# A change to a kernel

A Trainium2 kernel in Tile. Each change is traced through the code before it is run; then its result is given, and at the end why.

## The inputs

From the reference program:

~~~python
D_MODEL = 1024
BATCH = 1
SEQ = 1024
DEPTH = 1
ATTN_HEADS = 8
ATTN_HEAD_DIM = 64
ATTN_WIDTH = ATTN_HEADS * ATTN_HEAD_DIM
DILATED_PATTERNS = ((128, 1), (512, 4), (2048, 16))
ATTN_BLOCK = 128
N_BUCKETS = 32
MAX_DISTANCE = 2048
NEG_INF = -1e30
HGRN_HEADS = 8
HGRN_KEY_DIM = 128
HGRN_VAL_DIM = 128
HGRN_FDIM = HGRN_HEADS * HGRN_KEY_DIM
HGRN_WIDTH = HGRN_HEADS * HGRN_VAL_DIM
HGRN_CHUNK = 64
IN_WIDTH = 4 * ATTN_WIDTH + 2 * HGRN_FDIM + 2 * HGRN_WIDTH + 2 * D_MODEL
EPS = 1e-6
kernel_name = "hybrid_dilated_attn_hgrn2_gated_merge"
_drawn_inputs = setup_inputs
def setup_inputs(seed: int = 0) -> dict:
    key = jax.random.key(seed)
    ks = jax.random.split(key, 13)
    D = D_MODEL
    nrm = lambda k, shape, fan_in: jax.random.normal(k, shape, jnp.float32) * fan_in ** -0.5
    return {
        "x": jax.random.normal(ks[0], (BATCH, SEQ, D), jnp.float32),
        "c": jax.random.normal(ks[1], (BATCH, D), jnp.float32),
        "w_ada": nrm(ks[2], (DEPTH, D, 3 * D), D),
        "b_ada": 0.02 * jax.random.normal(ks[3], (DEPTH, 3 * D), jnp.float32),
        "norm_g": 1.0 + 0.05 * jax.random.normal(ks[4], (DEPTH, D), jnp.float32),
        "w_in": nrm(ks[5], (DEPTH, D, IN_WIDTH), D),
        "hgrn_onorm_g": 1.0 + 0.05 * jax.random.normal(ks[6], (DEPTH, HGRN_VAL_DIM), jnp.float32),
        "w_branch_a": nrm(ks[7], (DEPTH, ATTN_WIDTH, D), ATTN_WIDTH),
        "w_branch_b": nrm(ks[8], (DEPTH, HGRN_WIDTH, D), HGRN_WIDTH),
        "w_out": nrm(ks[9], (DEPTH, D, D), D),
        "rel_bias": 0.5 * jax.random.normal(ks[10], (N_BUCKETS, ATTN_HEADS), jnp.float32),
        "hgrn_lb": 0.5 * jax.random.normal(ks[11], (DEPTH + 1, HGRN_FDIM), jnp.float32),
        "final_g": 1.0 + 0.05 * jax.random.normal(ks[12], (D,), jnp.float32),
    }
def setup_inputs(seed=0):
    import zlib
    import numpy as np
    out = dict(_drawn_inputs(seed))
    spreads = {}
    factors = {'b_ada': 3.341, 'norm_g': 2.793, 'hgrn_onorm_g': 3.719, 'hgrn_lb': 5.468}
    for name, (base, spread) in spreads.items():
        noise = np.random.default_rng([zlib.crc32(name.encode()), seed]).standard_normal(out[name].shape)
        drawn = base * np.exp(spread * noise) if base else spread * noise
        out[name] = __import__('jax').numpy.asarray(drawn.astype(out[name].dtype))
    for name, factor in factors.items():
        out[name] = (out[name] * factor).astype(out[name].dtype)
    return out
~~~

## The kernel

This version passes the check below. Parts that the changes do not touch are left out, as marked.

~~~python
import math
from contextlib import ExitStack
import numpy as np
import concourse.bass as bass
import concourse.tile as tile
from concourse import mybir
from concourse._compat import with_exitstack
F32 = mybir.dt.float32
F32R = mybir.dt.float32r
BF16 = mybir.dt.bfloat16
I32 = mybir.dt.int32
AF = mybir.ActivationFunctionType
# ... lines 13 to 15 left out
P = 128
S = 1024
D = 1024
# ... lines 19 to 22 left out
NHB = 8
# ... lines 24 to 29 left out
LEVELS = (1, 2, 4, 8, 16)
C_C, C_G, C_B, C_LB, C_ON, C_W = 0, 8, 16, 40, 56, 64
K_ID, K_M, K_W = 0, 128, 128 + 32 * 6
def _consts():
# ... lines 34 to 48 left out
    for h in LEVELS:
        masks.append(((p // h) % 2 == 0) & (t // h == p // h + 1))
# ... lines 51 to 59 left out
class Stream:
# ... lines 61 to 66 left out
    def piece(self, load):
        self.pieces.append(load)
        self.dead.append(False)
# ... lines 70 to 73 left out
    def issue(self):
        while len(self.tiles) < len(self.pieces):
            n = len(self.tiles)
            if n >= 2 * RAW0 and self.more is None:
# ... lines 78 to 82 left out
            self.tiles.append(self.pieces[n](n))
    def add(self, prep, run):
        self.steps.append((prep, run))
# ... lines 86 to 96 left out
    def after(self, products, f):
        self.later.append([products, f])
    def run_later(self, everything=False):
        due = []
        for item in self.later:
            item[0] -= 1
            if item[0] <= 0 or everything:
                due.append(item)
# ... lines 105 to 107 left out
    def ahead(self, at, steps=AHEAD):
        self.issue()
        while self.prepped < min(len(self.steps), at + 1 + steps):
# ... lines 111 to 113 left out
    def step(self):
        if self.cur is None:
# ... lines 116 to 126 left out
    def need(self, key):
        while self.at < self.keys[key]:
            if not self.step():
                break
    def finish(self):
        self.catch_up()
        while self.step():
            pass
        while self.later:
            self.run_later(True)
class Filler:
    def __init__(self, stream):
        self.stream, self.owed, self.rate, self.limit = stream, 0.0, 1.0, 0
    def __call__(self, amount):
        self.owed += amount * self.rate
        while self.owed >= 1 and self.stream.at < self.limit:
# ... lines 143 to 145 left out
def hybrid_layer(ctx: ExitStack, tc: tile.TileContext, x, w_ada, b_ada, w_in, w_branch_a, w_branch_b, w_out,
# ... lines 147 to 150 left out
    wpool = ctx.enter_context(tc.tile_pool(name="wpool", bufs=4))
    dram = ctx.enter_context(tc.tile_pool(name="dram", bufs=1, space=DRAM))
    hctx = ctx.enter_context(ExitStack())
    hpool = hctx.enter_context(tc.tile_pool(name="hpool", bufs=1))
    ctx.enter_context(tc.tile_pool(name="edge", bufs=1, side="right")).tile([P, 8], F32, name="edge")
# ... lines 156 to 167 left out
    def add_blocks(pool, *names):
        for n in names:
            X[n] = tuple(pool.tile([P, 4, 512], F32R, name=f"{n}{p}") for p in "hl")
    add_blocks(hpool, "b11", "t1")
    toep_d = dram.tile([NH, TOEP], F32, name="toep_d")
    d8 = lambda name, n=8: dram.tile([n, P, S], F32, name=name)
# ... lines 174 to 186 left out
    def banks():
        order.append(order.pop(0))
# ... lines 189 to 195 left out
    def split(src):
        hi = wpool.tile([P, 4, P], F32R, name="w_hi")
        lo = wpool.tile([P, 4, P], F32R, name="w_lo")
        nc.scalar.copy(hi, src)
# ... lines 200 to 212 left out
    def add_pair(src, col_a, col_b, ev_a, ev_b, key=None):
# ... lines 214 to 217 left out
        def tt(out_, a, b_, op):
            nc.vector.tensor_tensor(out_, a, b_, op)
        def prep_s1():
            s.append(wpool.tile([P, 4, P], F32, name="w_s", bufs=1))
# ... lines 222 to 242 left out
        def product(which, x, start, end):
            def run(parts):
                hi, lo = parts
                if which not in b:
                    b[which] = bank(c["tags"]["ABC".index(which)])
                xh, xl = X[x]
                for k in range(4):
                    mm3(b[which], hi[:, k], lo[:, k], xh[:, k], xl[:, k], start and k == 0, k == 3, not start)
                    if k < 3:
                        yield
                end()
            return run
        def first(parts):
# ... lines 256 to 258 left out
            return product("A", "b11", True, keep("A", "p1"))(parts)
        def keep(which, name):
            def end():
                c[name] = ctile()
                nc.scalar.copy(c[name], b[which])
            return end
# ... lines 265 to 270 left out
        stream.add(prep_s1, product("C", "t1", True, keep("C", "p5")))
        stream.catch_up()
        stream.add(prep_s2, product("A", "t2", False, keep("A", "u2")))
        stream.add(prep_s4, product("C", "b22", False, result("C", "u2", ev_a, 1)))
        stream.add(prep_12, product("B", "b21", True, result("B", "p1", ev_a, 0)))
        stream.add(prep_s3, product("A", "t3", False, result("A", "p5", ev_b, 1)))
        stream.put_off(prep_22, product("A", "t4", False, lambda: ev_b(b["A"], 0, True)), key)
    def add_unit(src, col, rhs, ev, key=None, n=2, pre=None, alloc=None):
# ... lines 279 to 281 left out
        def add_half(kh):
# ... lines 283 to 288 left out
            def run(parts):
                hi, lo = parts
                for th in range(2):
                    if th not in b:
                        b[th] = alloc() if alloc else bank(banks())
                    for k in range(4):
                        xh, xl = rhs(kh, th, k)
                        mm3(b[th], hi[:, k], lo[:, k], xh, xl, kh == 0 and k == 0, kh == n - 1 and k == 3)
                        if k < 3:
                            yield
                    if kh == n - 1:
                        ev(b[th], th, True)
                    if th == 0:
                        yield
# ... lines 303 to 312 left out
    def as_ct(src, psum):
# ... lines 314 to 316 left out
        nc.scalar.copy(t, src)
# ... lines 318 to 322 left out
    def ev_silu(dst):
        def ev(src, th, psum):
# ... lines 325 to 327 left out
            nc.vector.tensor_tensor(out_, src, t, ALU.mult)
            nc.sync.dma_start(dst[:, half_of(th)], out_)
        return ev
    def ev_f(h):
        def ev(src, th, psum):
            t = ctile() if psum else src
            nc.scalar.activation(t, src, AF.Sigmoid)
            nc.vector.tensor_scalar(t, t, oml[:, h:h + 1], lb[:, h:h + 1], ALU.mult, ALU.add)
            nc.sync.dma_start(fb_d[h][:, half_of(th)], t)
        return ev
    def ev_split(n, scale):
        def ev(src, th, psum):
            hi = ctile(F32R)
            if scale == 1.0:
                nc.scalar.copy(hi, src)
# ... lines 343 to 347 left out
            else:
                nc.vector.scalar_tensor_tensor(lo, src, scale, hi.bitcast(F32), ALU.mult, ALU.subtract)
# ... lines 350 to 357 left out
    def ev_v(p, wait=2):
        def ev(src, th, psum):
            t = as_ct(src, psum)
            def turn():
# ... lines 362 to 364 left out
                for n in (0, 2):
                    vs = ctile(F32R).rearrange("p (a h e) -> p a h e", a=2, h=2)
                    got = pt[:, n:n + 2].rearrange("p a (h e) -> p a h e", h=2)
                    nc.scalar.copy(vs[:, :, :, 0:E], got)
                    sub(vs[:, :, :, E:P], got, vs[:, :, :, 0:E])
# ... lines 370 to 374 left out
    def ev_i(h):
        def ev(src, th, psum):
            t = as_ct(src, psum)
            def turn():
# ... lines 379 to 382 left out
                nc.scalar.copy(it, pt.rearrange("p a b -> p (a b)"))
# ... lines 384 to 395 left out
    nc.vector.tensor_tensor(lb, e0, tm, ALU.mult)
    nc.vector.tensor_scalar(oml, lb, -1.0, 1.0, ALU.mult, ALU.add)
# ... lines 398 to 423 left out
    with ExitStack() as st:
        px = st.enter_context(tc.tile_pool(name="ps_x", bufs=1, space=PSUM))
        pm = st.enter_context(tc.tile_pool(name="ps_main", bufs=1, space=PSUM))
# ... lines 427 to 435 left out
        for a in range(2):
            nc.vector.tensor_tensor(scz[:, :, a, a], sc, sm[:, C_C:C_C + KT], ALU.mult)
# ... lines 438 to 444 left out
        lp = lx.enter_context(tc.tile_pool(name="startl", bufs=1))
# ... lines 446 to 452 left out
        def load_x(t):
            if t < 4:
                xs.append(lp.tile([P, D], F32, name=f"x{t}"))
            else:
                if t % 2 == 0:
                    late_x.append(hpool.tile([P, 2, D], F32, name=("t4h", "t4l")[t // 2 - 2]))
                xs.append(late_x[-1][:, t % 2])
            nc.sync.dma_start(xs[t], x[t * P:(t + 1) * P, :])
        def load_wa(c):
            was[c] = []
            for a in range(2):
                col = (D, 0)[a] + 256 * c
                for q in range(2):
                    w = lp.tile([P, 4, 256], F32, name=f"wa{2 * a + q}", bufs=2)
                    nc.sync.dma_start(w, w_ada_k[:, 4 * q:4 * q + 4, col:col + 256])
                    was[c].append(w)
        pmods = {}
        def mod_rows(c):
# ... lines 471 to 477 left out
            nc.scalar.copy(rows[c], pmods[c][:, 0:256])
        def mod_turn(c):
# ... lines 480 to 487 left out
            nc.vector.tensor_tensor(mods[:, 0, js], mods[:, 0, js], sm[:, C_G + 2 * c:C_G + 2 * c + 2], ALU.mult)
        def square_x(t, on_act):
            if on_act:
                nc.scalar.activation(junk[0], xs[t], AF.Square, accum_out=ss[:, t:t + 1])
            else:
                nc.vector.tensor_tensor_reduce(junk[1], xs[t], xs[t], 1.0, 0.0, ALU.mult, ALU.add, ss[:, t:t + 1])
        def root_x(t):
            nc.vector.tensor_scalar(rs[:, t:t + 1], ss[:, t:t + 1], 1.0 / D, EPS, ALU.mult, ALU.add)
            nc.gpsimd.tensor_tensor(rs[:, t:t + 1], rs[:, t:t + 1], half[:, 0:1], ALU.pow)
        def scale_x(t, on_act):
            if on_act:
                nc.scalar.mul(xs[t], xs[t], rs[:, t:t + 1])
            else:
                nc.vector.tensor_scalar(xs[t], xs[t], rs[:, t:t + 1], None, ALU.mult)
        def high_first(n):
            firsts[n] = [wpool.tile([P, 4, P], F32R, name=name) for name in ("w_hi", "w_lo")]
            nc.scalar.copy(firsts[n][0], stream.tiles[ids[n]])
# ... lines 505 to 512 left out
        def turn_x(t):
            turned_x[t] = []
            for q in range(2):
# ... lines 516 to 518 left out
                turned_x[t].append(ps)
        def keep_x(t):
            for q, copy in enumerate((nc.scalar.copy, nc.vector.tensor_copy)):
                copy(xt[0][:, 4 * q:4 * q + 4, t * P:t * P + P], turned_x[t][q])
# ... lines 523 to 531 left out
        def make_h(j, th, ps=None):
            hj = xt[th][:, j]
            got = hj if ps is None else ps
            hi, lo = X[NAMES[j // 4, th]]
            s, b = mods[:, 0, j:j + 1], mods[:, 1, j:j + 1]
            if j < 2:
                nc.scalar.activation(hi[:, j % 4], got, AF.Identity, bias=b, scale=s)
                nc.vector.tensor_scalar(hj, got, s, b, ALU.mult, ALU.add)
            else:
                nc.scalar.activation(hj, got, AF.Identity, bias=b, scale=s)
                nc.scalar.copy(hi[:, j % 4], hj)
# ... lines 543 to 554 left out
        def block_sum(name, c):
            s, u = slice(2 * c, 2 * c + 2), slice(2 * c + 4, 2 * c + 6)
            to, a, b_ = {"t1": (xt[0][:, s], xt[1][:, s], xt[0][:, s]), "t3": (xt[1][:, s], xt[1][:, u], xt[1][:, s]),
# ... lines 558 to 560 left out
            return [lambda: nc.vector.tensor_tensor(to, a, b_, ALU.subtract),
                    lambda: nc.scalar.copy(hi[:, s], to), lambda: sub(lo[:, s], to, hi[:, s])]
        sums = [("t1", 0), ("t1", 1), ("t3", 0), ("t2", 0), ("t3", 1), ("t2", 1), ("t4", 0), ("t4", 1)]
        under_way = []
        def tick(another=True):
            if sums and another:
                under_way.append(block_sum(*sums.pop(0)))
            for parts in under_way:
                parts.pop(0)()
            while under_way and not under_way[0]:
# ... lines 571 to 580 left out
        def load_piece():
            stream.tiles.append(stream.pieces[len(stream.tiles)](len(stream.tiles)))
# ... lines 583 to 587 left out
        nc.scalar.dma_start(lc, logc.to_broadcast([NH, TOEP]))
# ... lines 589 to 686 left out
        add_blocks(hctx.enter_context(tc.tile_pool(name="hpool2", bufs=1, reuse_waits="tile")),
                   "b21", "b22", "t2", "t3")
# ... lines 689 to 703 left out
        X["t4"] = tuple(hpool.tile([P, 4, 512], F32R, name=f"t4{p}") for p in "hl")
# ... lines 705 to 735 left out
    with ExitStack() as at:
# ... lines 737 to 742 left out
        def load_head(h):
# ... lines 744 to 746 left out
            while turned.get(("v", p)) != 2:
                stream.step()
            qp, k1, k2 = ([ap1.tile([P, 512], F32R, name=f"{n}{c}") for c in range(2)] for n in ("qp", "k1", "k2"))
            toep = ap1.tile([P, S], F32, name="toep")
# ... lines 751 to 755 left out
        def load_half(h, c):
            qp, k1, k2, toep, _ = heads[h]
            if h == 0 and c == 1:
                got = last_v[0][:, 0, 0, 0:1].bitcast(F32)
                for t in (qp[1], k1[1], k2[1]):
                    nc.gpsimd.tensor_copy(t[:, 0:1], got)
                nc.gpsimd.tensor_copy(toep[:, 512:513], got)
# ... lines 763 to 766 left out
            for dst, n in ((qp, 4 * p), (k1, 4 * p + 2), (k2, 4 * p + 3)):
                for hh in range(2):
                    nc.gpsimd.dma_start(dst[c][E * hh:E * hh + E],
                                        qk_d[n + hh if dst is qp else n][r, half_of(c)].bitcast(F32R))
# ... lines 771 to 773 left out
        def score(h, i):
# ... lines 775 to 791 left out
            nc.vector.tensor_scalar(s[:, :kw], s[:, :kw], st2[:, 3:4], None, ALU.mult)
            return s
        def turn(h, j, m, pn):
            pt = pools["t"].tile([P, 4, P], F32, name="pt").rearrange("p a b -> p (a b)")
            for kk in range(2):
                kt = 2 * m + kk
                for b in range(2):
                    if kt <= 2 * j + b:
                        c0 = kk * 256 + (b * P if kt <= 2 * j else 0)
                        nc.tensor.transpose(pt[:, c0:c0 + P], pn[b][:, kt * P:(kt + 1) * P], ident)
# ... lines 802 to 804 left out
            nc.scalar.copy(pth[:, :w], pt[:, :w])
            sub(ptl[:, :w], pt[:, :w], pth[:, :w])
            return pth, ptl
        def value(h, j, m, parts):
            vq, hh = heads[h][4], h % 2
            po = po2[:, j % 2]
            for kk in range(2):
                kt = 2 * m + kk
                c0, n = kk * 256, (256 if kt <= 2 * j else P)
                for a, src in enumerate(parts):
                    nc.tensor.matmul(po[:, 256 - n:256], vq[kt // 4][:, kt % 4], src[:, c0:c0 + n],
                                     start=kt == 0 and a == 0, stop=kt == 2 * j + 1 and a == 1)
            if m == j:
                t1 = ap1.tile([E, 256], F32, name="t1")
                oa = ap2.tile([E, 256], F32, name="oa")
                nc.scalar.copy(t1, po[E:2 * E])
# ... lines 821 to 824 left out
        def begin(n):
            if n < len(items):
                h, j = items[n]
                rows[n] = []
                for i in (2 * j, 2 * j + 1):
                    rows[n].append(score(h, i))
# ... lines 831 to 836 left out
                    yield
        late = []
        def run_late(keep):
            while len(late) > keep:
# ... lines 841 to 849 left out
        for n, (h, j) in enumerate(items):
            nxt = begin(n + 1)
            for m in range(j + 1):
                late.append((h, j, m, turn(h, j, m, rows[n])))
# ... lines 854 to 865 left out
        run_late(0)
    with ExitStack() as ba:
        b1p = ba.enter_context(tc.tile_pool(name="ba1", bufs=1, **right))
        b2p = ba.enter_context(tc.tile_pool(name="ba2", bufs=2, **right))
        oas = [tuple(b1p.tile([P, 4, 512], F32R, name=f"oa{p}{th}") for p in "hl") for th in range(2)]
        fill.limit = in_gating
        fill.rate = 1.0
        for m in range(4):
            for th in range(2):
                o, z = (b2p.tile([P, 512], F32, name="oar", bufs=7) for _ in range(2))
                nc.gpsimd.dma_start(z, z_d[m][:, half_of(th)])
                nc.gpsimd.dma_start(o, oa_d[m][:, half_of(th)])
                nc.vector.tensor_tensor(o, o, z, ALU.mult)
                hi, lo = oas[th]
                nc.scalar.copy(hi[:, m], o)
                sub(lo[:, m], o, hi[:, m])
                fill(8)
        def branch_a(m):
            g = []
            def pre():
                for th in range(2):
                    g.append(b2p.tile([P, 512], F32, name="oar", bufs=7))
                    nc.sync.dma_start(g[th], ga_d[m][:, half_of(th)])
            def ev(ps, th, psum):
                nc.scalar.activation(g[th], g[th], AF.Sigmoid)
                nc.vector.tensor_tensor(g[th], ps, g[th], ALU.mult)
                nc.sync.dma_start(ya_d[m][:, half_of(th)], g[th])
            add_unit(wba_k, m * P, lambda kh, th, k: [t[:, k] for t in oas[th]], ev, n=1, pre=pre)
        for m in range(KT):
            branch_a(m)
        stream.key("ya")
        pair_fq(2)
        stream.need("ya")
    psx.close()
    pair_iz(2)
    for h in range(3, NHB):
        pair_fq(h)
        pair_iz(h)
    for m in (2, 4, 6):
        pair(GB + m * P, GB + m * P + P, ev_raw(gb_d[m]), ev_raw(gb_d[m + 1]))
    with ExitStack() as hg:
        g1 = hg.enter_context(tc.tile_pool(name="hg1", bufs=1, **right))
        g2 = hg.enter_context(tc.tile_pool(name="hg2", bufs=2, **right))
        pp = hg.enter_context(tc.tile_pool(name="ps_p", bufs=2, **again))
        pools["t"] = hg.enter_context(tc.tile_pool(name="ps_tr", bufs=1, **again))
        pou = hg.enter_context(tc.tile_pool(name="ps_ou", bufs=2, **again))
        half = g1.tile([P, 16], F32, name="halfh")
        nc.gpsimd.memset(half, -0.5)
        am = g1.tile([P, 8, P], F32, name="amat")
        nc.gpsimd.memset(am, 0.0)
        qb = g1.tile([P, 2, S], F32, name="qb")
        kk = g1.tile([P, S], F32, name="kk")
        qq = qb[:, 1]
        its, fqs, zss = {}, {}, {}
        def load_f(h):
            stream.need(f"f{h}")
            stream.need(f"h{h}")
            while turned.get(("i", h)) != 2:
                stream.step()
            fq = fqs[h] = g2.tile([P, S], F32, name="tot")
            nc.sync.dma_start(fq, fb_d[h])
            nc.sync.dma_start(qb[:, 0], qb_d[h])
            it = its[h] = g2.tile([P, 8, P], F32, name="it")
            nc.sync.dma_start(it, ib_d[h])
        def load_z(h):
            zss[h] = []
            for th in range(2):
                z = g2.tile([P, 512], F32, name="zs")
                nc.sync.dma_start(z, zb_d[h][:, half_of(th)])
                zss[h].append(z)
        def make_k(h):
            nc.vector.tensor_scalar(kk, fqs[h], -1.0, 1.0, ALU.mult, ALU.add)
        def mask(n):
            return kc[:, K_M + 32 * n:K_M + 32 * n + 32].unsqueeze(1).to_broadcast([P, 8, 32])
        def c3(t):
            return t.rearrange("p (c t) -> p c t", c=8)
        def recurrence(h):
            fq = tot = fqs[h]
            iv = its[h]
            nc.vector.tensor_tensor(qq, qb[:, 0], fq, ALU.mult)
# ... lines 946 to 998 stand in the diff
            kt = g1.tile([P, 8, P], F32, name="kt")
            for g in range(2):
                pt = pou.tile([P, 4, P], F32, name="pou") if g == 0 else pools["t"].tile([P, 4, P], F32, name="pt")
                for c in range(4):
                    nc.tensor.transpose(pt[:, c], kk[:, (4 * g + c) * P:(4 * g + c + 1) * P], ident)
                nc.scalar.copy(kt[:, 4 * g:4 * g + 4], pt)
# ... lines 1005 to 1011 stand in the diff
                for cc in range(4):
                    c = 4 * g + cc
                    if c < 7:
                        nc.tensor.matmul(pu[:, cc], kt[:, c], iv[:, c], start=True, stop=True)
                for cc in range(4):
                    c = 4 * g + cc
                    if c == 0:
                        nc.vector.tensor_copy(st(1), pu[:, cc])
                    elif c < 7:
                        nc.vector.scalar_tensor_tensor(st(c + 1), st(c), fq[:, c:c + 1], pu[:, cc],
                                                       ALU.mult, ALU.add)
            ss = g2.tile([P, 8], F32, name="ssh")
            on = g1.tile([P, 8, P], F32, name="kt")
            for g in range(2):
                yield 1.9
                po = pou.tile([P, 4, P], F32, name="pou")
                for cc in range(4):
                    c = 4 * g + cc
                    nc.tensor.matmul(po[:, cc], am[:, c], iv[:, c], start=True, stop=c == 0)
                    if c > 0:
                        nc.tensor.matmul(po[:, cc], qq[:, c * P:(c + 1) * P], st(c), start=False, stop=True)
                jk = g1.tile([P, P], BF16, name="jk")
                for cc in range(4):
                    nc.scalar.activation(jk, po[:, cc], AF.Square, accum_out=ss[:, 4 * g + cc:4 * g + cc + 1])
                sg = ss[:, 4 * g:4 * g + 4]
                nc.vector.tensor_scalar(sg, sg, 1.0 / P, EPS, ALU.mult, ALU.add)
                nc.gpsimd.tensor_tensor(sg, sg, half[:, 0:4], ALU.pow)
                nc.vector.tensor_tensor(on[:, 4 * g:4 * g + 4], po, sg.unsqueeze(2).to_broadcast([P, 4, P]), ALU.mult)
            yield 3.3
            for g in range(2):
                pt = pou.tile([P, 4, P], F32, name="pou") if g == 0 else pools["t"].tile([P, 4, P], F32, name="pt")
                for cc in range(4):
                    nc.tensor.transpose(pt[:, cc], on[:, 4 * g + cc], ident)
                z, hi = zss[h][g], ctile(F32R)
                nc.vector.scalar_tensor_tensor(z, pt.rearrange("p c t -> p (c t)"), sm[:, C_ON:C_ON + 1], z,
                                               ALU.mult, ALU.mult)
                nc.scalar.copy(hi, z)
                nc.sync.dma_start(ob_d[2 * h][:, half_of(g)], hi.bitcast(F32))
                sub(z, z, hi)
                nc.sync.dma_start(ob_d[2 * h + 1][:, half_of(g)], z)
                yield 1.3
        load_f(0)
        make_k(0)
        fill.owed, fill.limit = 0.0, len(stream.steps)
        fill.rate = (len(stream.steps) - stream.at - 4) * 4 / NHB / 34.0
        for _ in range(16):
            stream.step()
        for h in range(NHB):
            for us in recurrence(h):
                fill(us)
        stream.finish()
    mx.close()
    cctx.close()
    pq = ctx.enter_context(tc.tile_pool(name="ps_q", bufs=8, **again))
    qbank = lambda: pq.tile([P, 512], F32, name="pq")
    OB = [X[n] for n in ("b11", "b21", "t2", "t1")]
    for h in range(NHB):
        for p in range(2):
            nc.gpsimd.dma_start(OB[h // 2][p][:, 2 * (h % 2):2 * (h % 2) + 2],
                                ob_d[2 * h + p].rearrange("p (a b) -> p a b", a=2).bitcast(F32R))
    def obs(kh, th, k):
        h = 4 * kh + k
        return [t[:, 2 * (h % 2) + th] for t in OB[h // 2]]
    with ExitStack() as mg:
        m1 = mg.enter_context(tc.tile_pool(name="mg1", bufs=1, **right))
        Y = [X["t3"], X["b22"], X["t4"], tuple(m1.tile([P, 4, 512], F32R, name=f"y{p}") for p in "hl")]
        gate = m1.tile([P, D], F32, name="gate")
        m2 = ExitStack()
        m2p = m2.enter_context(tc.tile_pool(name="mg2", bufs=2, **right))
        def branch_b(m):
            ya, gb = [], []
            def pre():
                for th in range(2):
                    ya.append(m2p.tile([P, 512], F32, name="yar", bufs=4))
                    nc.sync.dma_start(ya[th], ya_d[m][:, half_of(th)])
                    gb.append(m2p.tile([P, 512], F32, name="gbr", bufs=4))
                    nc.sync.dma_start(gb[th], gb_d[m][:, half_of(th)])
                    nc.scalar.activation(gb[th], gb[th], AF.Sigmoid)
            def ev(ps, th, psum):
                nc.vector.tensor_tensor(gb[th], ps, gb[th], ALU.mult)
                nc.vector.tensor_tensor(ya[th], ya[th], gb[th], ALU.add)
                yh, yl = (t[:, 2 * (m % 2) + th] for t in Y[m // 2])
                nc.scalar.copy(yh, ya[th])
                sub(yl, ya[th], yh)
            return pre, ev
        def first_two():
            got = [branch_b(m) for m in range(2)]
            ids = [piece(wbb_k, m * P, kh) for kh in range(2) for m in range(2)]
            ps = []
            def add_half(kh):
                def prep():
                    if kh == 0:
                        for pre, _ in got:
# ... lines 1105 to 1108 left out
                def run(parts):
                    if kh == 0:
                        ps.extend([qbank() for _ in range(2)] for _ in range(2))
                    for k in range(4):
# ... lines 1113 to 1116 left out
                        if k < 3:
                            yield
                    if kh == 1:
                        for u in range(2):
                            for th in range(2):
                                got[u][1](ps[u][th], th, True)
# ... lines 1123 to 1130 left out
        def add_wo(k):
# ... lines 1132 to 1138 left out
            def prep():
                wo[k] = []
                for c in range(2):
                    raw = stream.tiles[ids[c]].rearrange("p a b -> p (a b)")
                    nc.vector.tensor_tensor(raw, raw, gate[:, half_of(c)], ALU.mult)
# ... lines 1144 to 1148 left out
                    nc.scalar.copy(hi, raw)
                    sub(lo, raw, hi)
                    wo[k].append((hi, lo))
                stream.done(*ids)
            def run(parts):
                return
                yield
# ... lines 1156 to 1159 left out
        def gate_sum():
            nc.scalar.activation(scg, sm[:, C_C:C_C + KT], AF.Sigmoid)
            nc.vector.tensor_tensor(scg, scg, sm[:, C_C:C_C + KT], ALU.mult)
            for k in range(KT):
                wg = m2p.tile([P, D], F32, name="ld")
                nc.sync.dma_start(wg, w_ada[k * P:(k + 1) * P, 2 * D:3 * D])
                if k == 0:
                    nc.vector.tensor_scalar(acc, wg, scg[:, 0:1], None, ALU.mult)
                else:
                    nc.vector.scalar_tensor_tensor(acc, wg, scg[:, k:k + 1], acc, ALU.mult, ALU.add)
# ... lines 1170 to 1172 left out
        nc.sync.dma_start(bg, b_ada[:, 2 * D:3 * D].to_broadcast([P, D]))
# ... lines 1174 to 1182 left out
        with ExitStack() as fo:
# ... lines 1184 to 1188 left out
            nc.sync.dma_start(fg, final_g.to_broadcast([P, D]))
            def finish(t, pst):
# ... lines 1191 to 1199 left out
                def end(th):
                    total(slice(512 * th, 512 * th + 512), pst[th], th)
                    if th == 1:
                        nc.vector.tensor_tensor(s4[:, 2:3], s4[:, 0:1], s4[:, 1:2], ALU.add)
                        nc.vector.tensor_scalar(s4[:, 2:3], s4[:, 2:3], 1.0 / D, EPS, ALU.mult, ALU.add)
                        nc.gpsimd.tensor_tensor(s4[:, 3:4], s4[:, 2:3], half, ALU.pow)
                        nc.vector.scalar_tensor_tensor(xo, xr, s4[:, 3:4], fg, ALU.mult, ALU.mult)
                        nc.sync.dma_start(out[ts, :], xo)
                def last(sl, ps, a):
                    total(sl, ps, a)
                    nc.vector.tensor_tensor(xo[:, sl], xr[:, sl], fg[:, sl], ALU.mult)
                    if a == 1:
                        nc.vector.tensor_tensor(s4[:, 0:1], s4[:, 0:1], s4[:, 1:2], ALU.add)
                        nc.vector.tensor_scalar(s4[:, 0:1], s4[:, 0:1], 1.0 / D, EPS, ALU.mult, ALU.add)
                    if a == 2:
                        nc.vector.scalar_tensor_tensor(s4[:, 2:3], s4[:, 2:3], 1.0 / D, s4[:, 0:1], ALU.mult, ALU.add)
# ... lines 1216 to 1218 left out
                        nc.vector.tensor_scalar(xo[:, 512:], xo[:, 512:], s4[:, 3:4], None, ALU.mult)
# ... lines 1220 to 1235 left out
            for t in range(4, 8):
# ... lines 1237 to 1243 left out
                else:
                    pst.append(qbank())
# ... lines 1246 to 1250 left out
def _arrays(inputs):
# ... lines 1252 to 1257 left out
    return {
        "x": f["x"].reshape(S, D), "w_ada": f["w_ada"].reshape(D, 3 * D), "b_ada": f["b_ada"].reshape(1, 3 * D),
# ... lines 1260 to 1264 left out
def kernel(**inputs):
# ... lines 1266 to 1269 left out
    for name, a in _arrays(inputs).items():
        a = np.ascontiguousarray(a)
        arrays[f"in_{name}_dram"] = a
        args.append(nc.dram_tensor(f"in_{name}_dram", a.shape, mybir.dt.from_np(a.dtype), kind="ExternalInput").ap())
    for i, (shape, dtype) in enumerate(_OUTS):
        dt = mybir.dt.from_np(np.dtype(dtype))
        args.append(nc.dram_tensor(f"out_{i}_dram", shape, dt, kind="ExternalOutput").ap())
# ... lines 1277 to 1279 left out
    return r.results[0]["out_0_dram"].reshape(1, S, D)
~~~

## The check

Each version is built for the chip and then run in the instruction-level simulator with its race detector on. The run must end, and the outputs must be finite and agree with the reference within bounds. A version can fail by a data race, a semaphore race, a deadlock, NaN or inf, wrong values, a read of memory that it has not written, or a refusal by the build. The simulator fills memory that was never written with NaN and refuses most reads of bytes that still belong to an earlier tile. Tile gives a tile its slot at its first write; tiles of one tag take their slots in the order in which the code first writes them, while other ready work may be reordered; a deadlock over slots is found when the kernel is built. The race detector takes semaphore waits and drains, with what follows from them, as order. Queue order serves between TensorE's matmuls and transposes, except in the row-tile case below; on another engine it does not order a compute instruction's write after an earlier compute instruction's read, whatever the distance. It also counts as data races, when nothing orders them, two engines on one PSUM bank and 32-partition quadrant, reads included; two matmuls from different row tiles of one tiling mode into one bank and quadrant; and two Pool instructions in which different Q7 cores both read or both write the same 16 partitions, the cores being counted from each operand's start partition. A wait on an engine's compute instruction covers its earlier compute instructions. Most reads of SBUF or PSUM bytes last written under another tensor's name are refused, padding included.

## Change 1, to the kernel above

~~~diff
--- before.py
+++ after.py
@@ -946,53 +946,68 @@
             yield 4.0
             dg = g1.tile([P, 256], F32, name="dg")
             d3 = c3(dg)
-            def small(n):
+            def small(n, k_, q_):
                 pl = pp.tile([P, 512], F32, name="pp")[:, :256 * n].rearrange("p (c n t) -> p c n t", c=8, n=n)
                 for c in range(8):
                     for b in range(4):
                         o = c * P + b * 32
-                        nc.tensor.matmul(pl[32 * b:32 * b + 32, c], kk[:, o:o + 32], qb[:, 2 - n:2, o:o + 32],
-                                         start=True, stop=True)
+                        to = pl[32 * b:32 * b + 32, c]
+                        if n == 2:
+                            nc.tensor.matmul(to, k_[:, o:o + 32], q_[:, :, o:o + 32], start=True, stop=True)
+                        else:
+                            nc.tensor.matmul(to[:, 0], k_[:, o:o + 32], q_[:, o:o + 32], start=True, stop=True)
                 return pl
-            n, hl = S // 2, 1
-            while hl < P:
-                q4 = qq.rearrange("p (n two t) -> p n two t", two=2, t=hl)
-                k4 = kk.rearrange("p (n two t) -> p n two t", two=2, t=hl)
+            def wide(hl, k_, q_):
+                pl = pp.tile([P, 512], F32, name="pp")[:, :4 * hl].rearrange("p (c t) -> p c t", c=4)
+                for c in range(8):
+                    for o in range(0, P, 2 * hl):
+                        to = o + hl * (c % 2)
+                        nc.tensor.matmul(pl[to:to + hl, c // 2], k_[:, c * P + o:c * P + o + hl],
+                                         q_[:, c * P + o + hl:c * P + o + 2 * hl], start=True, stop=True)
+                return pl
+            def keep(hl, pl):
+                if hl == 1:
+                    nc.vector.tensor_tensor(d3, pl[:, :, 0], mask(0), ALU.mult)
+                if hl <= 16:
+                    nc.vector.copy_predicated(d3, mask(1 + LEVELS.index(hl)).bitcast(I32), pl[:, :, 1 if hl == 1 else 0])
+                    return
+                pairs = am.rearrange("p (c two) t -> p two c t", two=2)
+                for odd in range(2):
+                    for o in range(0, P, 2 * hl):
+                        nc.scalar.copy(pairs[o:o + hl, odd, :, o + hl:o + 2 * hl],
+                                       pl[o + hl * odd:o + hl * odd + hl])
+            def halves(t, hl):
+                return t.rearrange("p (n two t) -> p n two t", two=2, t=hl)
+            def grow(fq, hl):
+                n = S // (2 * hl)
                 t3 = fq[:, :2 * n].rearrange("p (n two) -> p n two", two=2)
-                if hl <= 16:
-                    pl = small(2 if hl == 1 else 1)
-                    if hl == 1:
-                        nc.vector.tensor_tensor(d3, pl[:, :, 0], mask(0), ALU.mult)
-                    nc.vector.copy_predicated(d3, mask(1 + LEVELS.index(hl)).bitcast(I32), pl[:, :, 1 if hl == 1 else 0])
-                else:
-                    pl = pp.tile([P, 512], F32, name="pp")[:, :4 * hl].rearrange("p (c t) -> p c t", c=4)
-                    for c in range(8):
-                        for o in range(0, P, 2 * hl):
-                            to = o + hl * (c % 2)
-                            nc.tensor.matmul(pl[to:to + hl, c // 2], kk[:, c * P + o:c * P + o + hl],
-                                             qq[:, c * P + o + hl:c * P + o + 2 * hl], start=True, stop=True)
-                    pairs = am.rearrange("p (c two) t -> p two c t", two=2)
-                    for odd in range(2):
-                        for o in range(0, P, 2 * hl):
-                            nc.scalar.copy(pairs[o:o + hl, odd, :, o + hl:o + 2 * hl],
-                                           pl[o + hl * odd:o + hl * odd + hl])
-                k_end = t3[:, :, 1:2].to_broadcast([P, n, hl])
-                nc.vector.tensor_tensor(k4[:, :, 0, :], k4[:, :, 0, :], k_end, ALU.mult)
-                q_end = t3[:, :, 0:1].to_broadcast([P, n, hl])
-                nc.vector.tensor_tensor(q4[:, :, 1, :], q4[:, :, 1, :], q_end, ALU.mult)
-                if fq is tot:
-                    tn = g1.tile([P, S // 2], F32, name="totn")
-                    other = tot, tn
-                else:
-                    tn = other[0] if fq is other[1] else other[1]
+                k0, q1 = halves(kk, hl)[:, :, 0], halves(qq, hl)[:, :, 1]
+                nc.vector.tensor_tensor(k0, k0, t3[:, :, 1:2].to_broadcast([P, n, hl]), ALU.mult)
+                nc.vector.tensor_tensor(q1, q1, t3[:, :, 0:1].to_broadcast([P, n, hl]), ALU.mult)
+                tn = tots[hl.bit_length() % 2]
                 nc.vector.tensor_tensor(tn[:, :n], t3[:, :, 0], t3[:, :, 1], ALU.mult)
-                fq = tn
-                n //= 2
-                hl *= 2
-                yield 2.6
-                if hl == 8:
+                return tn
+            tots = tot, g1.tile([P, S // 2], F32, name="totn")
+            for levels in ((1,), (2, 4), (8, 16), (32, 64)):
+                hl = levels[0]
+                from_ = [(kk, qb if hl == 1 else qq)]
+                if len(levels) == 2:
+                    kc_ = g1.tile([P, S], F32, name="kt")
+                    qc_ = g1.tile([P, S], F32, name="st")
+                    nc.scalar.copy(halves(kc_, hl)[:, :, 0], halves(kk, hl)[:, :, 0])
+                    nc.scalar.copy(halves(qc_, hl)[:, :, 1], halves(qq, hl)[:, :, 1])
+                    from_.insert(0, (kc_, qc_))
+                    fq = grow(fq, hl)
+                got = []
+                for hl, (k_, q_) in zip(levels, from_):
+                    got.append(small(2 if hl == 1 else 1, k_, q_) if hl <= 16 else wide(hl, k_, q_))
+                for hl, pl in zip(levels, got):
+                    keep(hl, pl)
+                fq = grow(fq, levels[-1])
+                yield 2.6 * len(levels)
+                if 4 in levels:
                     load_z(h)
-                if hl == 32 and h + 1 < NHB:
+                if 16 in levels and h + 1 < NHB:
                     load_f(h + 1)
             for b in range(4):
                 nc.vector.tensor_copy(am[32 * b:32 * b + 32, :, 32 * b:32 * b + 32], d3[32 * b:32 * b + 32])
@@ -1005,7 +1020,7 @@
                 yield 1.3
             if h + 1 < NHB:
                 make_k(h + 1)
-            st_ = g1.tile([P, 7, P], F32, name="st")
+            st_ = g1.tile([P, 8, P], F32, name="st")
             st = lambda c: st_[:, c - 1]
             for g in range(2):
                 pu = pou.tile([P, 4, P], F32, name="pou")
~~~

### Trace

1. The diff, hunk by hunk.
- Hunk 1a: `small` takes `k_`, `q_`. n=2 uses `q_[:, :, o:o+32]`; n=1 uses `q_[:, o:o+32]` into `to[:, 0]`. PSUM tag `pp`, 2 slots.
- Hunk 1b: the loop body is split into `wide`, `keep`, `halves`, `grow`; `tn = tots[hl.bit_length() % 2]` over tags `tot` and `totn`.
- Hunk 1c: levels are grouped (1), (2,4), (8,16), (32,64). New `kc_` has tag `kt` and `qc_` has tag `st`, both [P,1024] fp32 in `g1` (1 slot). ScalarE copies half 0 of `kk` and half 1 of `qq`. Two `pp` tiles are live together. `load_z` and `load_f` get new conditions.
- Hunk 2: `st_` grows from [P,7,P] to [P,8,P].

2. Group (1,), hl=1. `from_ = [(kk, qb)]`, so `small(2, kk, qb)` takes `qb[:, :, o:o+32]`, which is the old `qb[:, 0:2, ...]`. `qb[:, 0]` comes from `load_f`, and `qq = qb[:, 1]` is written whole at the top of `recurrence`. `keep(1)` repeats the old pair of operations. `grow(fq, 1)` has n=512 and writes `totn[:, :512]`. Every byte read has a writer.

3. Does the `tots` alternation match the old one? The bit lengths of hl = 1, 2, 4, 8, 16, 32, 64 are 1 to 7, giving indices 1, 0, 1, 0, 1, 0, 1: totn, tot, totn, tot, totn, tot, totn. The source of each `grow` is the other tile, with n = 512, 256, 128, 64, 32, 16, 8. Each reads 2n columns, which, after the first, the previous `grow` wrote. The last leaves 8 columns in `totn`, and `fq[:, c:c+1]` reads c ≤ 6. The sequences are equal.

4. Group (2,4), head 0: what is written under the new names?
- `halves(kc_, 2)[:, :, 0]` covers columns 0, 1, 4, 5, 8, 9, …, 1020, 1021 of `kc_`.
- `halves(qc_, 2)[:, :, 1]` covers columns 2, 3, 6, 7, …, 1022, 1023 of `qc_`.
- No other line writes `kc_` or `qc_`. `grow` writes only `kk`, `qq` and `tn`.

So 512 of the 1024 columns of each tile stay unwritten.

5. What does `small(1, kc_, qc_)` read? `from_.insert(0, (kc_, qc_))` pairs the copies with level 2, and hl ≤ 16 selects `small`. The line is `nc.tensor.matmul(to[:, 0], k_[:, o:o + 32], q_[:, o:o + 32], start=True, stop=True)`. At c=0, b=0 it reads `kc_[:, 0:32]` and `qc_[:, 0:32]`, contiguous and unstrided. Columns 2, 3, 6, 7, …, 30, 31 of `kc_` and columns 0, 1, 4, 5, …, 28, 29 of `qc_` are outside the copies of step 4. The same holds at c=3, b=2 (o=448) and at c=7, b=3 (o=992). The old code read `kk` and `qq`, both written across all 1024 columns.

6. Does the mask make this harmless? The operand `k_` is stationary, so an unwritten `kc_` column spoils one output partition, and an unwritten `qc_` column spoils one output column. The mask is `((p // h) % 2 == 0) & (t // h == p // h + 1)`. For h=2 it selects p in half 0 and t in half 1, which are the written columns. `copy_predicated` would therefore drop the bad products, and the multiply by `mask(0)` occurs only at hl=1. The values could survive, but the SBUF read in step 5 is still made.

7. Whose bytes lie in the holes? There are two cases.
- On head 0, group (2,4), these are the first tiles of tags `kt` and `st` in `hg1`. That pool opens on the right side after `ba1` and `ba2` (also `**right`) have closed. `oas` holds 4 × 8 KiB and `oar` 7 × 2 KiB per partition, all written. The addresses are not printed. Bytes last written under `oa..` or `oar` are refused on a read.
- Group (8,16) does not depend on addresses. A new `kc_` takes the single `kt` slot, and its copy covers columns 0-7, 16-23, and so on. `small` reads 0:32. Column 8 was last written by the level-2 `kc_` tile (8 mod 4 = 0) and not by the new tile. For `qc_` the copy covers 8-15 and 24-31, and column 2 belongs to the level-2 `qc_`.

From head 1 on, the holes hold the previous head's `on` and `st_`. The simulator refuses this matmul's read of bytes that still belong to an earlier tile, and this read is met on every schedule.

8. Group (32,64). `wide(32)` reads `kc_` columns c·128+o to +32 for o = 0, 64, which is half 0, and `qc_` columns +32 to +64, which is half 1. Both are copied. `wide(64)` reads `kk` and `qq` after `grow(fq, 32)`, as required. This group's reads are covered.

9. Can the build deadlock over slots?
- `pp`: two tiles per group on 2 slots. The next group's first tile waits for `keep` of the previous group, whose VectorE or ScalarE instructions come earlier in the code and need only finished matmuls.
- `kt` order per head: kc_(2), kc_(8), kc_(32), `kt`, `on`. Each tile's readers are written before the next tile's first write. `on` is read by the final transposes before the next head's copy.
- `st` order: qc_ three times, then `st_`, read by the `po` matmuls before the next head.
- `load_f(h+1)` fires after `grow(16)`; the old one fired when hl became 32, the same point. `tot` has 2 slots. `load_z` still follows level 4.

No cycle of slot waits forms.

10. Neighbours and banks. The ScalarE copies read `kk` and `qq`, and `grow` on VectorE overwrites the same halves afterwards; Tile derives that write-after-read semaphore from the tile accesses. `grow(levels[-1])` likewise follows the second level's matmuls. The two live `pp` tiles sit in separate banks, so `keep` on one and matmuls into the other do not share a bank. All matmuls contract over 128 partitions and differ only in column tile. Each is a single group with `start=True`. Operands are fp32 in SBUF, and the strided copies step only free dimensions. The diff removes no explicit wait.

11. Space. Tag `kt` was already 4096 bytes. Tag `st` goes from 3584 to 4096 bytes, 512 more per partition. The total cannot be formed from the printed lines. `st(c)` uses indices 0 to 6, so the eighth slab is never read.

12. Weighing. The build has a small open risk from the 512 extra bytes, and no slot cycle or unordered access was found. The read in step 5 covers columns that the tile never wrote. It is probably refused at head 0, level 2, over leftover bytes of the earlier right-side pools. Level 8 reads bytes of the earlier `kt` and `st` tiles on every schedule. The forecast is a refused read of memory that the tile has not written.

Verdict before the run: it reads memory that it has not written, or goes out of bounds (chance of passing: 4 in 100).

### Result

The version read memory that it had not written, or went out of bounds.

~~~text
RuntimeError: Attempt to read data for sbuf tensor kt_5931 (id: 1017) accessed memory that's potentially conflicting with
  - oah1_4904 (line 870, id: 860)
~~~

## Trying a fix

Step 7 found this fault: `kt_5931` is a `kc_` tile in tag `kt`, read over the holes of step 5 where bytes last written as `oah1_4904` remain. A repair that leaves `kc_` and `qc_` as operands of `small` must write every column that `small` reads, in `qc_` as well as in `kc_`.

~~~diff
--- before.py
+++ after.py
@@ -995,6 +995,6 @@
                     kc_ = g1.tile([P, S], F32, name="kt")
                     qc_ = g1.tile([P, S], F32, name="st")
-                    nc.scalar.copy(halves(kc_, hl)[:, :, 0], halves(kk, hl)[:, :, 0])
-                    nc.scalar.copy(halves(qc_, hl)[:, :, 1], halves(qq, hl)[:, :, 1])
+                    nc.scalar.copy(kc_, kk)
+                    nc.scalar.copy(qc_, qq)
                     from_.insert(0, (kc_, qc_))
                     fq = grow(fq, hl)
~~~

Whole copies write all 1024 columns of `kc_` and `qc_` before the first `grow` of the group, so levels 2 and 8 read written, finite values and the masks keep the same products as before. Tile sizes are unchanged, and the failing version already passed the build. The copies now read the halves that the previous `grow` left alone, whose values are ready. A hidden fault in the later head stages is the small risk left. Chance of passing: 92 in 100.

The patched version passed the check.

The run confirms that whole copies remove the refused read and that nothing it hid fails the check; it was not run on a chip. The patch only quiets the check: if the masks are in the order of their levels, which left-out lines decide, the columns that it adds to the copies reach no kept product. It keeps the grouped levels. It gives up the half-sized copies, needlessly for group (32, 64), where `wide` reads copied halves. The forecast's "left alone" is false: `grow(fq, 1)` wrote columns 0, 2, 4, … of `kk`, which the copies read.

## Why change 1 failed

The rule is the check's: most reads of SBUF or PSUM bytes last written under another tensor's name are refused. Before the change `small` read `kk` and `qq`, written whole by `make_k` and the `qq` multiply.

On a chip a stale `kc_` column spoils one output partition and a stale `qc_` column one output column. `copy_predicated` selects neither, if mask `1 + LEVELS.index(hl)` is level hl's, which left-out lines decide.

On a chip. Only the checker objects to this; by the code and the pages no harm to the result on a chip follows if the masks are in that order (not run).

The trace in hindsight. Steps 4 and 5 decided it and hold. Two details were loose. `st_` never writes its eighth slab, so from head 1 on the holes of `qc_` in columns 896 to 1023 do not hold bytes of `st_`, as step 7 says. Group (1,) takes one `pp` tile, not the two of step 9.

The message settles step 7's doubt: the holes held leftover bytes of `oah1_4904`; it names no earlier `kt` tile, so the refusal likely came at head 0, level 2. The build accepted the 512 extra bytes of step 11 and found no slot cycle. The failing run did not show the level-8 read of step 7; the patched version lacks it, because each copy now writes its whole tile. Whose bytes lay in the holes at head 0, group (2,4), rested in step 7 on unprinted addresses, and the step said so; step 6 leaned on the left-out mask order.

To carry over. When a change gives an instruction a new scratch tile filled by a strided or partial write, compare the columns written under that tile with the full slice the instruction reads. A mask applied to the result afterwards does not excuse the read in this check.
